# A change to a kernel

A Trainium2 kernel in raw Bass. Each change is traced through the code before it is run; then its result is given, and at the end why.

## The inputs

From the reference program:

~~~python
D_MODEL = 2048
BATCH = 1
SEQ = 256
DEPTH = 1
HEAD_DIM = 128
N_HEADS_TOTAL = D_MODEL // HEAD_DIM
N_HEADS_A = N_HEADS_TOTAL // 2
N_HEADS_B = N_HEADS_TOTAL - N_HEADS_A
DIFF_QK_DIM = HEAD_DIM // 2
WIDTH_A = N_HEADS_A * HEAD_DIM
WIDTH_B = N_HEADS_B * HEAD_DIM
MIX_WIDTH = WIDTH_A + WIDTH_B
IN_PROJ_WIDTH = 3 * WIDTH_A + 3 * WIDTH_B
DILATED_PATTERNS = ((128, 1), (512, 4), (2048, 16))
D_FF = -(-8 * D_MODEL // (3 * 256)) * 256
ROPE_THETA = 10000.0
RMS_EPS = 1e-6
Q_BLOCK = 128
MLSTM_HEADS = 8
MLSTM_QK_DIM = 128
MLSTM_V_DIM = 256
MLSTM_QK_WIDTH = MLSTM_HEADS * MLSTM_QK_DIM
MLSTM_V_WIDTH = MLSTM_HEADS * MLSTM_V_DIM
CHUNK = 64
CONV_WIDTH = D_MODEL
CONV_GROUPS = 16
CONV_K = 3
EPS = 1e-6
SPLIT_WIDTHS = (
    MLSTM_QK_WIDTH, MLSTM_QK_WIDTH,
    MLSTM_V_WIDTH, MLSTM_V_WIDTH, MLSTM_V_WIDTH,
    MLSTM_HEADS, MLSTM_HEADS,
    CONV_WIDTH, CONV_WIDTH, CONV_WIDTH, CONV_WIDTH,
    D_MODEL, D_MODEL,
)
IN_WIDTH = sum(SPLIT_WIDTHS)
def setup_inputs(seed=0):
    out = dict(first_inputs(seed))
    for name, value in second_inputs(seed + 1).items():
        if name != "x":
            out[name + "_2"] = value
    return out
def setup_inputs(seed=0):
    import zlib
    import numpy as np
    out = dict(_drawn_inputs(seed))
    spreads = {}
    factors = {'g_pre_attn': 3.55,
     'g_out_a': 4.558,
     'lambda_q1': 4.378,
     'lambda_k1': 8.0,
     'lambda_q2': 200.0,
     'g_subln_b': 6.363,
     'g_post_attn': 3.449,
     'g_pre_ffn': 2.77,
     'g_post_ffn': 3.972,
     'norm1_w_2': 6.491,
     'b_ada_2': 5.319,
     'headnorm_w_2': 200.0,
     'lambda_k2': 3.005}
    for name, (base, spread) in spreads.items():
        noise = np.random.default_rng([zlib.crc32(name.encode()), seed]).standard_normal(out[name].shape)
        drawn = base * np.exp(spread * noise) if base else spread * noise
        out[name] = __import__('jax').numpy.asarray(drawn.astype(out[name].dtype))
    for name, factor in factors.items():
        out[name] = (out[name] * factor).astype(out[name].dtype)
    return out
~~~

## The kernel

This version passes the check below. Parts that the changes do not touch are left out, as marked.

~~~python
import math
from collections import namedtuple
from contextlib import ExitStack
import numpy as np
import concourse.bass as bass
from concourse import mybir
F32 = mybir.dt.float32
F32R = mybir.dt.float32r
I32 = mybir.dt.int32
ALU = mybir.AluOpType
ACT = mybir.ActivationFunctionType
AX = mybir.AxisListType
RADD = bass.bass_isa.ReduceOp.add
P = 128
D = 2048
S = 256
NT = S // P
NK = D // P
HD = 128
NH = 8
QKD = 64
# ... lines 22 to 31 left out
BIG = 1e30
# ... lines 33 to 36 left out
ADA_CHUNKS, ADA_OF_C, ADA_FIRST = 144, 96, 32
# ... lines 38 to 40 left out
TWO_PI_2 = float(np.float32(np.floor((2 * math.pi - TWO_PI_1) * 2 ** 21) / 2 ** 21))
TWO_PI_3 = float(np.float32(2 * math.pi - TWO_PI_1 - TWO_PI_2))
# ... lines 43 to 53 left out
EARLY = 4
# ... lines 55 to 57 left out
def first_half(h):
    if h < 8 * EARLY:
        n, g = divmod(h, EARLY)
# ... lines 61 to 63 left out
def first_bank(g):
    return 2 * g if g < EARLY else 2 * (g % 2)
def is_direct(h):
    return h < 8 * EARLY and first_half(h)[0] in DIRECT
# ... lines 68 to 74 stand in the diff
            return i, at.index(h - off)
    return None
def v_at(h):
# ... lines 78 to 133 left out
class Section:
    def __init__(self, plan, name, body, n_iter, groups=0):
        self.name, self.body, self.n_iter, self.groups = name, body, n_iter, groups
# ... lines 137 to 140 left out
        self.chunk0, self.half0, self.ada0, self.group0 = plan.chunks, plan.halves, plan.ada, plan.groups
        self.items, half, ada = [], 0, 0
        slot_gain = [0] * RAWS
        for j, (kind, *what) in enumerate(body):
            slot = j % RAWS
            slot_gain[slot] += 16
            self.items.append(dict(kind=kind, what=what, slot=slot, j=j, half=half, ada=ada,
                                   landed=slot_gain[slot]))
            if kind == "W":
                half += 2
            else:
                ada += 1
        self.slot_gain = slot_gain
        self.landed0 = list(plan.landed)
        self.before = list(plan.last)
        n = n_iter
        plan.chunks += n * self.n_chunks
        plan.halves += n * self.n_halves
        plan.ada += n * self.n_ada
# ... lines 160 to 163 left out
    def freed(self, it, i):
        if it["kind"] == "W":
            return "W", self.half(i, it["half"]) + 2
        return "A", self.ada_chunk(i, it["ada"]) + 1
# ... lines 168 to 182 left out
class Plan:
    def __init__(self):
        self.chunks = self.halves = self.ada = self.groups = 0
# ... lines 186 to 194 stand in the diff
    return body
def ffn_body():
    body = []
    for c in range(11 * NK // 2):
        body.append(("W", c // 8, 2 * (c % 8)))
        if 5 * c // 11 != 5 * (c + 1) // 11:
            body.append(("A",))
    return body
def down_body():
    body = []
    for k in range(NKF):
        body.append(("W", k))
        if k < 36 and k % 3:
            body.append(("A",))
    return body
def make_plan():
# ... lines 211 to 217 left out
    add("second", [("W", g, k) for g in range(GROUPS_2) for k in range(0, NK, 4)], 1, groups=GROUPS_2)
    assert plan.ada == ADA_CHUNKS
    return secs
# ... lines 221 to 228 stand in the diff
    with ctx:
        ctx.enter_context(nc.allow_non_contiguous_dma(reason="256 positions as a column"))
        def sb(name, shape, dt=F32):
            return ctx.enter_context(nc.sbuf_tensor(name, shape, dt))
# ... lines 233 to 235 left out
        RAW = sb("RAW", [P, RAWS, 2048])
        HI = sb("HI", [P, HLS, 1024], F32R)
        LO = sb("LO", [P, HLS, 1024], F32R)
# ... lines 239 to 249 stand in the diff
        BIAS = sb("BIAS", [P, 2, 1024])
        C_ROW = BIAS[:].rearrange("p a b -> p (a b)")
        SMALL = sb("SMALL", [P, 224])
        WIFH = sb("WIFH", [P, NK, 16], F32R)
        WIFL = sb("WIFL", [P, NK, 16], F32R)
        POSI = sb("POSI", [P, NT], I32)
        RF = 20880
        R = sb("R", [P, RF])
        max_dram = nc.dram_tensor("max_rows", [MH, S], F32, kind="Internal").ap()
        mod_dram = nc.dram_tensor("mod_rows", [1, len(GATE_AT) * D], F32, kind="Internal").ap()
        POSF, RSTD, SQ, MEANSQ, ROOT = (SMALL[:, n:n + 2] for n in (0, 2, 4, 6, 8))
        LDOT, LEXP, LAM = SMALL[:, 10:12], SMALL[:, 12:14], SMALL[:, 14:15]
        MCOL = SMALL[:, 16:48].rearrange("p (g u h) -> p g u h", g=2, u=NT)
        MSQ, MROOT = SMALL[:, 48:64], SMALL[:, 64:80]
        HSQ, HROOT = SMALL[:, 80:112], SMALL[:, 112:144]
        DEN_A, DEN_B = SMALL[:, 144:145], SMALL[:, 145:146]
        NEG = lambda sc, n=1: SMALL[:, 146 + sc % 8:146 + sc % 8 + n]
        DEN = lambda sc, n=1: SMALL[:, 154 + sc % 8:154 + sc % 8 + n]
        RB0 = lambda e: SMALL[:, 162 + 2 * (e % 4):164 + 2 * (e % 4)]
        RA0 = lambda i: SMALL[:, 16 + 2 * i:18 + 2 * i]
        SQG = SMALL[:, 48:56].rearrange("p (u g) -> p u g", u=NT)
        B_IF = SMALL[0:2 * MH, 176:177]
        def region(at, *shape):
            n = int(np.prod(shape))
            assert at + n <= RF, (at, shape)
            v = R[:, at:at + n]
            if len(shape) == 2:
                return v.rearrange("p (a b) -> p a b", a=shape[0])
            if len(shape) == 3:
                return v.rearrange("p (a b c) -> p a b c", a=shape[0], b=shape[1])
            return v
        XN = region(0, NT, D)
        HT = region(4096, 4, 2 * S)
        JUNK = region(6144, 2048)
# ... lines 284 to 290 stand in the diff
        XT = region(4096, NK, S)
        JUNKX = region(8192, 2048)
        WHOLE = region(8192, 4, 1024)
# ... lines 294 to 307 left out
        OCB = region(20608, 2, HD)
        OCA = [region(14336 + 256 * n, NT, HD) for n in range(4)]
        GG = region(17024, 2048)
        YG = region(0, NT, D)
        FT = region(0, NKF, S)
# ... lines 313 to 315 left out
        YT = region(8208, NK, S)
# ... lines 317 to 325 left out
        QKT = region(19856, 512)
# ... lines 327 to 333 left out
        GG2 = region(4096, 2048)
        NORMF = region(6144, 2048)
        POST2 = region(0, 2, NT, 512)
# ... lines 337 to 343 stand in the diff
            qk_t qt_ready s_done neg_ready exp_done t_ready scaled attn_ready r_ready pt_t pt_ready pv_done o_done oc_ready ssq_done
            head_ms head_root mix_rstd mix_ready mix_t mtb_ready part_out wo_sq wo_out y0_ready
            gg_in post_done
# ... lines 347 to 364 left out
        FIRST_W = [it for it in secs["first"].items if it["kind"] == "W"]
# ... lines 366 to 372 left out
        def as_it_is(h):
            n, g = divmod(h, EARLY)
# ... lines 375 to 385 left out
        def _(sp):
            def load(sec, it, chunk):
                sp.dma_start(RAW[:, it["slot"], :], chunk).then_inc(landed[it["slot"]], 16)
            def ada_dma(sec, it):
                load(sec, it, w_mod[sec.ada_chunk(0, it["ada"])])
            def slot_wait(sec, it):
# ... lines 392 to 404 stand in the diff
            for it in sec.items:
                slot_wait(sec, it)
                if it["kind"] == "A":
                    ada_dma(sec, it)
                    continue
                load(sec, it, w_ffn[it["half"] // 2])
            sec = secs["down"]
            for it in sec.items:
                slot_wait(sec, it)
                if it["kind"] == "A":
                    ada_dma(sec, it)
                    continue
                load(sec, it, w_down[it["what"][0]])
            sp.wait_ge(s.ada_step, ADA_OF_C)
            sec = secs["second"]
            for it in sec.items:
                g, k = it["what"]
                _, at = source_of(g)
                if k == 0 and g < PROJ_B:
                    if g >= 4:
                        sp.wait_ge(s.group_out, left(g - 4))
                    sp.dma_start(BIAS4[:, g % 4, :], b_in_2[0:1, at:at + 512].to_broadcast([P, 512]))\
                      .then_inc(bias_in[g % 4], 16)
                freed = sec.slot_free(0, it)
                sp.wait_ge(s.lo_ready if freed[0] == "W" else s.ada_step, freed[1])
                load(sec, it, w_second[it["half"] // 2])
            for n, (u, cols) in enumerate(((0, slice(0, 1024)), (0, slice(1024, 2048)), (1, slice(0, 512)), (1, slice(512, 1280)))):
                sp.wait_ge(s.out_ready, n + 1)
                sp.dma_start(out[0, u * P:(u + 1) * P, cols], X[:, u, cols]).then_inc(s.out_done, 16)
            sp.wait_ge(s.out_done, 80)
        @block.gpsimd
        def _(pool):
            def gate_rows(n, rows):
                v = mod_dram[:, n * D:(n + 1) * D]
                pool.wait_ge(s.gate_ready, n + 1)
# ... lines 440 to 446 stand in the diff
            pool.dma_start(MASKB, k_mask_b).then_inc(s.mask_in, 16)
            pool.wait_ge(s.s_done, 16)
            gate_rows(0, GGA)
            pool.wait_ge(s.post_done, 4)
            pool.dma_start(C_ROW_2, c_rows[1:2, :].to_broadcast([P, D])).then_inc(s.c_2_in, 16)
# ... lines 452 to 454 left out
            pool.dma_start(WIF, w_gates.rearrange("p (k n) -> p k n", k=NK)).then_inc(s.m_in, 16)
            pool.dma_start(B_IF, b_gates).then_inc(s.m_in, 16)
# ... lines 457 to 461 left out
            for n in range(MH):
                pool.dma_start(MAXB[:, n, :], max_dram[n:n + 1, :].to_broadcast([P, S])).then_inc(s.max_in, 16)
            pool.wait_ge(s.hat_ready, 4)
            gate_rows(2, GG2)
            pool.dma_start(NORMF, normf_w_2[None, :].to_broadcast([P, D])).then_inc(s.normf_in, 16)
        @block.scalar
        def _(act):
            link = chain(act, s.act_chain)
            def hi_half(sec, i, it, hf):
# ... lines 471 to 474 left out
                if is_direct(h):
                    wait(act, s.half_used, h + 1 - 4 * EARLY // len(DIRECT))
                    act.activation(as_it_is(h), whole, ACT.Copy).then_inc(s.hi_ready, 1)
                    return
                wait(act, s.half_used, h + 1 - HLS)
                act.activation(HI[:, (it["half"] + hf) % HLS, :], whole, ACT.Copy).then_inc(s.hi_ready, 1)
# ... lines 481 to 486 left out
            def down_halves():
                sec = secs["down"]
                for it in sec.items:
                    if it["kind"] != "W":
# ... lines 491 to 494 left out
                    act.activation(XH[:, k % 4, :], FT[:, k, :], ACT.Copy).then_inc(s.xs_hi, 1)
                    for hf in range(2):
                        if k == 1 and hf == 1:
                            group_evac(10)
                        hi_half(sec, 0, it, hf)
                    if k == 3:
# ... lines 501 to 506 stand in the diff
                    act.activation(junk, src_of(u), ACT.Square, accum_out=SQ[:, u:u + 1]).then_inc(s.sq_done, 1)
            squares.done = 0
            def root(v):
                act.wait_ge(s.ms_ready, v + 1)
                act.activation(ROOT, MEANSQ, ACT.Sqrt).then_inc(s.root_ready, 1)
            def root_table():
                act.activation(SMALL[:, 174:175], ONES[:, 0:1], ACT.Sqrt)
# ... lines 514 to 520 left out
            def piece_squares(u, n, done):
                act.wait_ge(s.post_done, done)
                act.activation(next_junk(), X[:, u, 1024 * n:1024 * n + 1024], ACT.Square, accum_out=SQP[:, u, n:n + 1])\
                   .then_inc(s.sq_done, 1)
            def modulate(t, n, us):
# ... lines 526 to 529 left out
                for kk in range(2):
                    k = 2 * n + kk
                    m = act.activation(modulated(n, us)[:, kk, :], turned_to(t, n, us)[:, kk, :], ACT.Identity,
                                       bias=MOD[:, MOD_AT[t] + k:MOD_AT[t] + k + 1], scale=SCALE[:, k:k + 1])
                m.then_inc(s.pair_out, 1)
                act.wait_ge(s.pair_out, no)
                act.activation(XH[:, 2 * n:2 * n + 2, positions_of(us)], modulated(n, us), ACT.Copy).then_inc(s.xh_ready, 1)
# ... lines 537 to 558 stand in the diff
                               ACT.Copy).then_inc(s.xt_out, 1)
            def tables():
                act.wait_ge(s.lam_ready, 1)
                act.activation(SIN, SIN, ACT.Sin).then_inc(s.cs_done, 1)
                act.activation(COS, COS, ACT.Sin).then_inc(s.cs_done, 1)
                act.activation(LEXP, LDOT, ACT.Exp).then_inc(s.cs_done, 1)
            sec = secs["first"]
            def x_pair(n):
# ... lines 567 to 569 left out
                for k in (2 * n, 2 * n + 1):
                    link(act.activation(XT[:, k, :], XT[:, k, :], ACT.Identity, bias=MOD[:, 2 * k:2 * k + 1], scale=SCALE[:, k:k + 1]))
                act.activation(XH[:, 2 * n:2 * n + 2, :], XT[:, 2 * n:2 * n + 2, :], ACT.Copy).then_inc(s.xh_ready, 1)
            def v_evac(i):
# ... lines 574 to 576 left out
                act.activation(VO[:, :, at:at + 512], PS[:, first_bank(g):first_bank(g) + 2, :], ACT.Copy).then_inc(s.v_out, 1)
            def qk_evac(i, t):
                act.wait_ge(s.qk_t, 2 * i + t + 1)
                scale = 1.0 if i % 2 else -float(QKD if i < 4 else HD) ** -0.5
                act.activation(QT[i][:, 2 * t:2 * t + 2, :], PS[:, qk_turn_bank(i), :].rearrange("p (k t) -> p k t", t=S), ACT.Copy,
                               scale=scale).then_inc(s.qt_ready, 1)
            def unit_exps(e):
                nk = P * (unit(e)[1] + 1)
                act.wait_ge(s.neg_ready, e + 1)
                for sc in (2 * e, 2 * e + 1):
                    act.activation(PX[:, sc % 4, 0:nk], PX[:, sc % 4, 0:nk], ACT.Exp, bias=NEG(sc), scale=-1.0,
                                   accum_out=DEN(sc)).then_inc(s.exp_done, 1)
            def unit_second_map(e):
# ... lines 590 to 592 left out
                act.activation(px, px, ACT.Copy, scale=RB0(e)[:, 1:2]).then_inc(s.scaled, 1)
            def unit_pt(e):
# ... lines 595 to 597 left out
                act.activation(PT[:, 6 + e % 2, 0:nk], PS[:, 6, 0:nk], ACT.Copy).then_inc(s.pt_ready, 1)
            def unit_out(e):
# ... lines 600 to 602 left out
                act.activation(VO[:, u, 1024 + head * HD:1024 + head * HD + HD], PS[:, 7, 0:HD], ACT.Copy, scale=RB0(e)[:, 0:1])\
# ... lines 604 to 615 left out
            def dilated_pt(i):
                act.wait_ge(s.pt_t, 16 + i + 1)
                act.wait_ge(s.pv_done, 16)
                act.activation(PT[:, i, :], PS[:, 6, 0:384], ACT.Copy).then_inc(s.pt_ready, 1)
# ... lines 620 to 631 left out
            def head_root(n, slots):
                act.wait_ge(s.head_ms, n + 1)
                v = HROOT.rearrange("p (u h) -> p u h", u=NT)[:, :, slots]
                act.activation(v, v, ACT.Sqrt, scale=1.0 / 65536).then_inc(s.head_root, 1)
# ... lines 636 to 643 left out
            def mtb_evac(t):
                act.wait_ge(s.mix_t, t + 1)
                act.activation(MTB[:, 2 * t:2 * t + 2, :], PS[:, 4, :].rearrange("p (k t) -> p k t", t=S), ACT.Copy,
                               scale=MIXC[:, 1:2]).then_inc(s.mtb_ready, 1)
            def mixb_hi(t):
                act.wait_ge(s.half_used, 88 + 4 + t + 1)
                act.wait_ge(s.mtb_ready, t + 1)
                act.activation(XH[:, 8 + 2 * t:10 + 2 * t, :], MTB[:, 2 * t:2 * t + 2, :], ACT.Copy).then_inc(s.xh_ready, 1)
            def mixa_hi(b):
                act.wait_ge(s.half_used, 88 + 2 * b + 2)
                act.wait_ge(s.mix_t, 5 + b)
                act.activation(XH[:, 4 * b:4 * b + 4, :], PS[:, 4:6, :].rearrange("p b (k t) -> p (b k) t", t=S), ACT.Copy,
                               scale=MIXC[:, 0:1]).then_inc(s.xh_ready, 1)
            def part_evac():
                act.wait_ge(s.half_used, 100)
                act.activation(PART, PS[:, 0:2, :], ACT.Copy).then_inc(s.part_out, 1)
# ... lines 660 to 717 left out
            act.wait_ge(s.mixc_ready, 1)
            act.wait_ge(s.xt_out, 4)
            for h in range(sec.n_halves + 4):
# ... lines 721 to 723 left out
                    hi_half(sec, 0, FIRST_W[0], 0)
                    hi_half(sec, 0, FIRST_W[0], 1)
                if h < 8 * EARLY and h % EARLY == 0:
# ... lines 727 to 733 stand in the diff
                sec = secs["ffn"]
                out_squares(3, 3, PS[:, 0:2, :], 128, (0,))
                root_of(0, ROOT_OUT[0][0])
# ... lines 737 to 783 left out
            for it in sec.items:
# ... lines 785 to 787 left out
                for hf in range(2):
# ... lines 789 to 796 left out
                    if h == 20:
                        act.wait_ge(s.c_2_in, 16)
                        act.activation(C_ROW_2, C_ROW_2, ACT.Silu).then_inc(s.cact_ready, 1)
# ... lines 800 to 806 left out
            def exp_m():
                act.wait_ge(s.sum_m, 1)
                act.activation(ROWE, ROWE, ACT.Exp, scale=-1.0).then_inc(s.en_ready, 1)
            def m_exp(n):
                act.wait_ge(s.w_x, n + 1)
                for u, v in enumerate((WX[:, 0:256], WX[:, 256:384])):
                    act.activation(v, v, ACT.Exp, scale=-1.0, bias=MCOL[:, 0, u, n:n + 1]).then_inc(s.w_e, 1)
            def conv_last_tap(k):
                act.wait_ge(s.conv_t, k // 4 + 1)
                wait(act, s.conv_ready, k - 1)
                act.activation(CONV_Y[:, k % 2, :], UCT[:, k % 4, :], ACT.Copy, scale=COL[:, 80 + k:81 + k]).then_inc(s.conv_y, 1)
# ... lines 818 to 841 left out
            def last_merged_out():
                act.wait_ge(s.merge_t, 1)
                act.activation(YT[:, 12:16, :], PS[:, 4:6, :].rearrange("p b (k t) -> p (b k) t", t=S),
                               ACT.Copy).then_inc(s.mt_ready, 1)
# ... lines 846 to 851 left out
            def split_pair_hi(g, n):
# ... lines 853 to 863 left out
                act.activation(XH[:, 2 * n:2 * n + 2, :], stationary(g, n), ACT.Copy).then_inc(s.xh_ready, 1)
            def beside(h):
                if h == 4:
                    act.wait_ge(s.m_in, 48)
                    act.activation(WIFH[:], WIF, ACT.Copy).then_inc(s.wif_hi, 1)
# ... lines 869 to 907 left out
            act.wait_ge(s.rstd_ready, 2)
            act.wait_ge(s.x_normf, 4)
            v = X[:, 1, 1280:2048]
            act.activation(v, v, ACT.Copy, scale=RSTD[:, 1:2]).then_inc(s.last_ready, 1)
# ... lines 912 to 914 left out
        def _(pe):
            def products(ready, slot, slot_k, bank_of, first, last, rows=range(NT)):
# ... lines 917 to 923 left out
                pe.wait_ge(s.lo_ready, ready)
# ... lines 925 to 937 left out
            def narrow_low(sec, h, n, bank, stop, us):
                pe.wait_ge(s.lo_ready, sec.half(0, h) + 1)
# ... lines 940 to 958 left out
            def down_products():
# ... lines 960 to 969 left out
                for it in sec.items:
                    if it["kind"] != "W" or it["what"][0] < 2:
# ... lines 972 to 988 left out
            def turn(src):
                for b in range(4):
                    for kk in range(4):
                        k = 4 * b + kk
                        for u in range(NT):
                            at = (kk % 2) * S + u * P
                            m = pe.transpose(PS[:, 2 * b + kk // 2, at:at + P], src[:, u, k * P:(k + 1) * P], IDENT[:])
                    m.then_inc(s.src_t, 1)
            def turn_pair(t, n, us, rows):
                pe.wait_ge(s.rows_normed, rows)
                if n >= 4:
                    pe.wait_ge(s.pair_out, turn_no(t, n - 4, 1))
                for kk in range(2):
                    for i, u in enumerate(us):
# ... lines 1003 to 1009 stand in the diff
            used = [0]
            def bank_7_free():
                wait(pe, s.o_done, used[0])
            sec = secs["first"]
            def qk_turn(i, t):
# ... lines 1015 to 1018 left out
                for kk in range(2):
                    for u in range(NT):
                        cols = slice((2 * t + kk) * P, (2 * t + kk + 1) * P)
                        m = pe.transpose(PS[:, qk_turn_bank(i), kk * S + u * P:kk * S + (u + 1) * P], QKY[i % 2][:, u, cols], IDENT[:])
                m.then_inc(s.qk_t, 1)
            def unit_score(e):
                head, u = unit(e)
                j, rows, nk = head // 2, slice(QKD * (head % 2), QKD * (head % 2) + QKD), P * (u + 1)
# ... lines 1027 to 1034 left out
            def unit_turn(e):
# ... lines 1036 to 1039 left out
                for kk in range(u + 1):
                    m = pe.transpose(PS[:, 6, kk * P:(kk + 1) * P], PX[:, 2 * e % 4, kk * P:(kk + 1) * P], IDENT[:])
                m.then_inc(s.pt_t, 1)
            def unit_pv(e):
                head, u = unit(e)
                at = 1024 + head * HD
# ... lines 1046 to 1049 left out
                for kk in range(u + 1):
                    m = pe.matmul(PS[:, 7, 0:HD], PT[:, 6 + e % 2, kk * P:(kk + 1) * P], VO[:, kk, at:at + HD], start=kk == 0,
# ... lines 1052 to 1277 left out
        def _(dve):
            link = chain(dve, s.dve_chain)
            def split_half(sec, i, it, hf):
                h = sec.half(i, it["half"] + hf)
                dve.wait_ge(s.hi_ready, h + 1)
                if is_direct(h):
                    dve.memset(SMALL[:, 175:176], 0.0).then_inc(s.lo_ready, 1)
                    return
                slot = (it["half"] + hf) % HLS
                dve.tensor_tensor(LO[:, slot, :], RAW[:, it["slot"], hf * 1024:(hf + 1) * 1024],
                                  HI[:, slot, :].bitcast(F32), ALU.subtract).then_inc(s.lo_ready, 1)
            def ada_chunk(sec, it):
                a = sec.ada_chunk(0, it["ada"])
                w = RAW[:, it["slot"], :]
                dve.wait_ge(landed[it["slot"]], sec.landed(0, it))
                if a == ADA_OF_C:
                    dve.wait_ge(s.cact_ready, 2)
                dve.tensor_tensor_reduce(w, w, C_ROW if a < ADA_OF_C else C_ROW_2, 1.0, 0.0, ALU.mult, ALU.add,
# ... lines 1296 to 1301 left out
            def gate(n):
                v = MOD[:, GATE_AT[n]:GATE_AT[n] + NK]
                dve.wait_ge(s.ada_step, GATE_AT[n] + NK)
                add = dve.tensor_tensor(v, v, BCOL[:, GATE_AT[n]:GATE_AT[n] + NK], ALU.add)
# ... lines 1306 to 1309 left out
                dve.tensor_tensor(v, v, COL[:, 114 + 16 * n:130 + 16 * n], ALU.mult).then_inc(s.gate_ready, 1)
# ... lines 1311 to 1315 left out
            def turn(rows, columns, part):
                for a, b in part:
                    m = dve.transpose(columns(b, a), rows(a, b))
# ... lines 1319 to 1321 left out
            def f_turn(g, part):
# ... lines 1323 to 1325 left out
                columns = FT[:, 4 * g:4 * g + 4, :].rearrange("p k (u t) -> p u k t", u=NT)
                m = turn(lambda a, b: rows[q32(a), :, :, q32(b)], lambda b, a: columns[q32(b), :, :, q32(a)], BLOCKS[part:part + 1])
# ... lines 1328 to 1344 left out
            def mean_square(u, parts):
                link(dve.tensor_reduce(SQ[:, u:u + 1], parts, AX.X, ALU.add))
                dve.tensor_scalar(MEANSQ[:, u:u + 1], SQ[:, u:u + 1], 1.0 / D, EPS, ALU.mult, ALU.add).then_inc(s.ms_ready, 1)
# ... lines 1348 to 1350 left out
            def normed_rows(us, cols):
                for u in us:
                    m = dve.tensor_scalar(XN[:, u, cols], X[:, u, cols], RSTD[:, u:u + 1], None, ALU.mult)
                m.then_inc(s.rows_normed, 1)
            def residual_piece(src, u, n):
                cols = slice(1024 * n, 1024 * n + 1024)
# ... lines 1357 to 1410 left out
            def to_second():
                def out_part(u, n):
                    cols = slice(1024 * n, 1024 * n + 1024)
                    dve.tensor_tensor(YG[:, u, cols], PS[:, 4 * u + 2 * n:4 * u + 2 * n + 2, :].rearrange("p c n -> p (c n)"),
                                      GG[:, cols], ALU.mult).then_inc(s.wo_out, 1)
# ... lines 1416 to 1454 left out
                turned_low(1, 3, (0, 1))
                first_split(secs["second"], 3)
            link(dve.memset(ONES[:], 1.0))
# ... lines 1458 to 1464 stand in the diff
                dve.wait_ge(s.sq_done, 2)
# ... lines 1466 to 1473 stand in the diff
                for quarter, dst in ((0.0, SIN), (0.25, COS)):
                    link(dve.tensor_scalar(ANK, ANG, 1.0 / (2 * math.pi), quarter, ALU.mult, ALU.add))
                    link(dve.tensor_scalar(ANK, ANK, ROUND, None, ALU.add))
# ... lines 1477 to 1483 left out
            def lambdas():
                dve.wait_ge(s.attn_in, 64)
                link(dve.tensor_tensor_reduce(LAMJ, LAMV[:, 0, :], LAMV[:, 1, :], 1.0, 0.0, ALU.mult, ALU.add, LDOT[:, 0:1]))
                dve.tensor_tensor_reduce(LAMJ, LAMV[:, 2, :], LAMV[:, 3, :], 1.0, 0.0, ALU.mult, ALU.add, LDOT[:, 1:2])\
                   .then_inc(s.lam_ready, 1)
            def first_scale(n):
                v = MOD[:, 4 * n:4 * n + 4]
                dve.wait_ge(s.ada_step, 4 * n + 4)
                link(dve.tensor_tensor(v, v, BCOL[:, 4 * n:4 * n + 4], ALU.add))
                dve.scalar_tensor_tensor(out=SCALE[:, 2 * n:2 * n + 2], in0=MOD[:, 4 * n + 1:4 * n + 4:2], scalar=1.0,
                                         in1=COL[:, 2 * n:2 * n + 2], op0=ALU.add, op1=ALU.mult).then_inc(s.mod_ready, 1)
# ... lines 1495 to 1510 left out
            def rope(i):
                g = QK_GROUPS[i]
                if i == 0:
                    dve.wait_ge(s.cs_done, 3)
                    link(dve.tensor_tensor(LAM, LEXP[:, 0:1], LEXP[:, 1:2], ALU.subtract))
                    link(dve.tensor_scalar(LAM, LAM, LAMBDA_INIT, -1.0, ALU.add, ALU.mult))
                half, tab = (QKD // 2, 64) if i < 4 else (HD // 2, 0)
                heads = 256 // half
                dve.wait_ge(s.half_used, 29 + g if g < EARLY else 8 * g + 8)
# ... lines 1520 to 1522 left out
                def halves(v):
                    v = v.rearrange("p u (h e) -> p u h e", e=2 * half)
                    return v[:, :, :, 0:half], v[:, :, :, half:2 * half]
# ... lines 1526 to 1540 left out
            def unit_max(e):
                u = unit(e)[1]
                nk = P * (u + 1)
                if e == 0:
                    dve.wait_ge(s.mask_in, 32)
# ... lines 1546 to 1596 left out
            def out_gain(n, g, u=0):
                cols = slice(512 * g, 512 * g + 512)
                gain = GGA[:, cols].unsqueeze(1).to_broadcast([P, NT, 512])
                bank = 2 if g == 1 else 0
                if g == 3:
                    dve.wait_ge(s.wo_sq, 2 * n + 1 + u)
                    dve.tensor_tensor(VO[:, u, cols], PS[:, bank + u, :], GGA[:, cols], ALU.mult).then_inc(s.wo_out, 1)
                    return
                dve.wait_ge(s.wo_sq, 2 * n + 2)
                if g == 0:
                    dve.tensor_tensor(VO[:, :, cols], VO[:, :, cols], gain, ALU.mult).then_inc(s.wo_out, 1)
                else:
                    dve.tensor_tensor(VO[:, :, cols], PS[:, bank:bank + 2, :], gain, ALU.mult).then_inc(s.wo_out, 1)
# ... lines 1610 to 1655 left out
                if h == 129:
                    dve.wait_ge(s.xh_ready, 8)
                    modulation(1)
# ... lines 1659 to 1672 stand in the diff
                    h = it["half"] + hf
                    if h < 8 * EARLY and h % EARLY == 0:
                        x_low(h // EARLY)
# ... lines 1676 to 1683 left out
            for it in sec.items:
                if it["kind"] == "A":
# ... lines 1686 to 1745 left out
            def m_turn(n, part):
# ... lines 1747 to 1751 left out
                columns = QKT.rearrange("p (a u t) -> p u a t", a=2, u=NT)
# ... lines 1753 to 1755 left out
            def conv_turn(j, part):
# ... lines 1757 to 1760 left out
                columns = dst.rearrange("p k (u t) -> p u k t", u=NT)
# ... lines 1762 to 1765 left out
            def ha_turn(i, part):
                if part == 0:
                    dve.wait_ge(s.ha_ready, i + 1)
                for u in range(NT):
                    rows = V2[:, u, 2 * i:2 * i + 2, 0:MV].rearrange("p h (k c) -> p h k c", c=P)
                    columns = QK2[:, :, 512 * i:512 * i + 512].rearrange("p h (k t) -> p h k t", t=S)[:, :, :, u * P:u * P + P]
# ... lines 1772 to 1775 left out
            def merge_turn(i, part):
# ... lines 1777 to 1779 left out
                columns = YT[:, 4 * i:4 * i + 4, :].rearrange("p k (u t) -> p u k t", u=NT)
# ... lines 1781 to 1814 left out
            def leave(g):
                y = PS[:, bank_of(g):bank_of(g) + 2, :]
                dve.wait_ge(s.half_used, sec.half(0, 8 * g + 8))
                if g >= OUT_2:
                    i = g - OUT_2
                    cols = slice(512 * i, 512 * i + 512)
# ... lines 1821 to 1824 left out
                    dve.tensor_tensor(X[:, :, cols], X[:, :, cols], POST2[:, i % 2], ALU.add).then_inc(s.rows_2, 1)
# ... lines 1826 to 1938 left out
            def last_rows(u):
                g, cols = GROUPS_2 - 1, slice(1536, 2048)
# ... lines 1941 to 1945 left out
                dve.tensor_tensor(POST2[:, 1, u], PS[:, bank_of(g) + u, :], GG2[:, cols], ALU.mult).then_inc(s.group_out, 1)
# ... lines 1947 to 1956 left out
                if u:
                    dve.reciprocal(RSTD[:, 1:2], ROOT[:, 1:2]).then_inc(s.rstd_ready, 1)
                    dve.wait_ge(s.rstd_ready, 2)
                    dve.wait_ge(s.x_normf, 4)
                else:
                    link(dve.reciprocal(RSTD[:, 0:1], ROOT[:, 0:1]))
                    dve.wait_ge(s.x_normf, 3)
                for cols in ((slice(0, 1024), slice(1024, 2048)), (slice(0, 512), slice(512, 1280)))[u]:
                    v = X[:, u, cols]
                    dve.tensor_scalar(v, v, RSTD[:, u:u + 1], None, ALU.mult).then_inc(s.out_ready, 1)
            for u in range(NT):
                last_rows(u)
_INS = ["x", "lambda_q1", "lambda_k1", "lambda_q2", "lambda_k2", "b_in_2",
        "normf_w_2"]
def laid_out(inputs):
    w = {name: np.asarray(inputs[name])[0] for name in ("w_ada", "w_ada_2", "w_in", "w_out", "w_gate", "w_up", "w_down", "w_in_2",
# ... lines 1973 to 1975 left out
    def chunks(pieces):
        return np.stack([np.concatenate(p, axis=2).reshape(P, 2048) for p in pieces])
    turned = [w[name].T.reshape(-1, P, D) for name in ("w_ada", "w_ada_2")]
    def in_turn(a, b):
        return np.concatenate([np.stack([a[0:NK], a[NK:2 * NK]], axis=1).reshape(-1, *a.shape[1:]), a[2 * NK:], b])
    def first():
        for n in range(16):
            yield [np.concatenate([rows(w["w_in"][:, W_IN_COLS[g]:W_IN_COLS[g] + 512], 2 * k, 2)
                                   for g, k, *_ in (first_half(2 * n), first_half(2 * n + 1))], axis=1)]
# ... lines 1985 to 1998 left out
    def columns(*vectors):
        return np.concatenate([np.asarray(v).reshape(-1, P).T for v in vectors], axis=1)
    b_ada, b_ada_2 = (np.asarray(inputs[name])[0].reshape(-1, P) for name in ("b_ada", "b_ada_2"))
    return {"w_mod": in_turn(*turned), "w_first": chunks(first()), "w_ffn": chunks(ffn()),
            "w_down": w["w_down"].reshape(NKF, P, 2048), "w_second": chunks(second()),
# ... lines 2004 to 2012 stand in the diff
    causal = k <= q
    count = causal * ((q - k <= 128) * 1 + ((q - k) % 4 == 0) + ((q - k) % 16 == 0))
    mask_a = np.where(count > 0, -np.log(np.maximum(count, 1)), BIG)
    mask_b = np.where(causal, 0.0, BIG)
# ... lines 2017 to 2025 stand in the diff
    from concourse.bass_utils import run_bass_kernel_spmd as _run
    nc = _bacc.Bacc("TRN2", target_bir_lowering=False, num_devices=1)
    arrays, args = {}, {}
    for name, a in [(n, inputs[n]) for n in _INS] + list(laid_out(inputs).items()) + list(constants().items()):
        a = np.ascontiguousarray(a)
        arrays[f"in_{name}"] = a
        args[name] = nc.dram_tensor(f"in_{name}", a.shape, mybir.dt.from_np(a.dtype), kind="ExternalInput").ap()
    args["out"] = nc.dram_tensor("out_dram", (1, S, D), F32, kind="ExternalOutput").ap()
    build(nc, **args)
    r = _run(nc, [arrays], core_ids=[0])
    return r.results[0]["out_dram"]
~~~

## The check

Each version is built for the chip and then run in the instruction-level simulator with its race detector on. The run must end, and the outputs must be finite and agree with the reference within bounds. A version can fail by a data race, a semaphore race, a deadlock, NaN or inf, wrong values, a read of memory that it has not written, or a refusal by the build. The simulator fills memory that was never written with NaN and refuses most reads of bytes that still belong to an earlier tile.

## Change 1, to the kernel above

~~~diff
--- before.py
+++ after.py
@@ -68,7 +68,7 @@
 def qk_turn_bank(i):
     return 3 if i < 3 else 6 if i == 3 else 4
 ROPE_AT = [31, 33, 35, 37, 59, 67, 75, 83]
-QK_TURN_AT = [(33, 34), (35, 36), (37, 38), (39, 40), (58, 60), (66, 68), (74, 76), (82, 84)]
+QK_TURN_AT = [(32, 33), (34, 35), (37, 38), (39, 40), (58, 60), (66, 68), (74, 76), (82, 84)]
 def qk_turn_at(h, off):
     for i, at in enumerate(QK_TURN_AT):
         if h - off in at:
@@ -186,9 +186,10 @@
         self.landed = [0] * RAWS
         self.last = [None] * RAWS
 def first_body():
-    body = []
+    body = [("A",)] * 4
     for n in range(8):
-        body += [("A",)] * 4 + [("W", 2 * n), ("W", 2 * n + 1)]
+        ahead = [("A",)] * (2 if n < 7 else 0)
+        body += ahead + [("W", 2 * n)] + ahead + [("W", 2 * n + 1)]
     for c in range(16, 64):
         body.append(("W", c))
         body += [("A",)] * ADA_BEHIND.count(c)
@@ -221,8 +222,8 @@
 def turned_at(h):
     g, part = divmod(h - 22, 16)
     return (g, part) if 0 <= g < 11 else None
-def build(nc, x, c_rows, pos_cols, cols, bias_cols, lambda_q1, lambda_k1, lambda_q2, lambda_k2,
-          b_in_2, normf_w_2, w_mod, w_first, w_ffn, w_down, w_second, w_gates, b_gates, k_ident, k_inv, k_mask_a, k_mask_b,
+def build(nc, x, c_rows, pos_cols, smalls, lambda_q1, lambda_k1, lambda_q2, lambda_k2,
+          b_in_2, normf_w_2, w_mod, w_first, w_ffn, w_down, w_second, w_gates, b_gates, k_mask_a, k_mask_b,
           k_mask_m, out):
     secs = make_plan()
     ctx = ExitStack()
@@ -239,11 +240,10 @@
         XH = sb("XH", [P, NK, S], F32R)
         XL = sb("XL", [P, NK, S], F32R)
         X = sb("X", [P, NT, D])
-        IDENT = sb("IDENT", [P, P])
-        COL = sb("COL", [P, 146])
+        SMALLS = sb("SMALLS", [P, 514])
+        COL, BCOL, IDENT, INV = SMALLS[:, 0:146], SMALLS[:, 146:290], SMALLS[:, 290:418], SMALLS[:, 418:514]
         COL2 = COL[:, 96:114]
         MOD = sb("MOD", [P, ADA_CHUNKS])
-        BCOL = sb("BCOL", [P, ADA_CHUNKS])
         SCALE = sb("SCALE", [P, NK])
         MIXC = sb("MIXC", [P, 2])
         ONES = sb("ONES", [P, 1])
@@ -284,7 +284,6 @@
         C_ROW_2 = region(13312, 2048)
         ANG = region(16640, NT, 96)
         ANK = region(16832, NT, 96)
-        INV = region(17024, 96)
         LAMV = region(17120, 4, 64)
         LAMJ = region(17376, 64)
         VO = region(0, NT, 2048)
@@ -337,7 +336,7 @@
         JUNK2 = region(8208, 512)
         SQP = SMALL[:, 170:174].rearrange("p (u n) -> p u n", u=NT)
         SQ2 = SMALL[:, 176:184].rearrange("p (u i) -> p u i", u=NT)
-        names = """small_in c_in ident_in x_in mixc_ready cact_ready attn_in pos_in mask_in cs_done lam_ready
+        names = """small_in c_in x_in x_in_1 row_1 mixc_ready cact_ready attn_in pos_in mask_in cs_done lam_ready
             ada_step gate_ready gate_out c_2_in mod_ready first_rows hi_ready lo_ready half_used group_out
             sq_done ms_ready root_ready rstd_ready rows_normed src_t xt_out pair_t pair_out xh_ready x_ready
             act_chain dve_chain qk_out v_out qk_ready
@@ -392,13 +391,15 @@
                 freed = sec.slot_free(0, it)
                 if freed is not None:
                     sp.wait_ge(s.lo_ready if freed[0] == "W" else s.ada_step, freed[1])
+            sp.dma_start(C_ROW, c_rows[0:1, :].to_broadcast([P, D])).then_inc(s.c_in, 16)
             sec = secs["first"]
             for it in sec.items:
                 slot_wait(sec, it)
                 if it["kind"] == "A":
                     ada_dma(sec, it)
                     if it["j"] == 0:
-                        sp.dma_start(X[:], x[0].rearrange("(u p) d -> p u d", p=P)).then_inc(s.x_in, 16)
+                        for u in range(NT):
+                            sp.dma_start(X[:, u, :], x[0, u * P:(u + 1) * P, :]).then_inc((s.x_in, s.x_in_1)[u], 16)
                     continue
                 load(sec, it, w_first[it["what"][0]])
             sec = secs["ffn"]
@@ -440,7 +441,7 @@
                 pool.dma_start(v[0].rearrange("(t p) -> p t", p=P), MOD[:, GATE_AT[n]:GATE_AT[n] + NK]).then_inc(s.gate_out, 16)
                 pool.wait_ge(s.gate_out, 16 * n + 16)
                 pool.dma_start(rows, v.to_broadcast([P, D])).then_inc(s.gg_in, 16)
-            pool.wait_ge(s.x_in, 16)
+            pool.wait_ge(s.x_in, 32)
             for n, v in enumerate((lambda_q1, lambda_k1, lambda_q2, lambda_k2)):
                 pool.dma_start(LAMV[:, n, :], v.to_broadcast([P, QKD])).then_inc(s.attn_in, 16)
             pool.dma_start(MASKA, k_mask_a).then_inc(s.mask_in, 16)
@@ -501,6 +502,7 @@
                         root_table()
             def squares(src_of, junk):
                 for u in range(NT):
+                    act.wait_ge((s.x_in, s.x_in_1)[u], 16)
                     if u:
                         act.wait_ge(s.sq_done, squares.done)
                     squares.done += 1
@@ -537,22 +539,16 @@
             def first_hi(sec, h):
                 later = [it for it in sec.items if it["kind"] == "W"]
                 hi_half(sec, 0, later[h // 2], h % 2)
-            act.dma_start(C_ROW, c_rows[0:1, :].to_broadcast([P, D])).then_inc(s.c_in, 16)
+            act.dma_start(SMALLS[:], smalls).then_inc(s.small_in, 16)
             act.dma_start(POSI[:], pos_cols).then_inc(s.pos_in, 16)
-            act.dma_start(INV, k_inv.to_broadcast([P, 96])).then_inc(s.pos_in, 16)
-            act.dma_start(COL[:], cols).then_inc(s.small_in, 16)
-            act.dma_start(BCOL[:], bias_cols).then_inc(s.small_in, 16)
-            act.dma_start(IDENT[:], k_ident).then_inc(s.ident_in, 16)
             act.wait_ge(s.c_in, 16)
             act.activation(C_ROW, C_ROW, ACT.Silu).then_inc(s.cact_ready, 1)
             act.wait_ge(s.dve_chain, 1)
             root_table()
-            act.wait_ge(s.x_in, 16)
             squares(lambda u: X[:, u, :], JUNKX)
             root(0)
             act.wait_ge(s.rstd_ready, 1)
-            act.activation(XN[:, 0, :], X[:, 0, :], ACT.Copy, scale=RSTD[:, 0:1])
-            act.activation(XN[:, 1, :], X[:, 1, :], ACT.Copy, scale=RSTD[:, 1:2]).then_inc(s.rows_normed, 1)
+            act.activation(XN[:, 0, :], X[:, 0, :], ACT.Copy, scale=RSTD[:, 0:1]).then_inc(s.rows_normed, 1)
             for b in range(4):
                 act.wait_ge(s.src_t, b + 1)
                 act.activation(XT[:, 4 * b:4 * b + 4, :], PS[:, 2 * b:2 * b + 2, :].rearrange("p b (k t) -> p (b k) t", t=S),
@@ -727,7 +723,7 @@
                     x_pair(h // EARLY)
                 if 2 <= h < sec.n_halves:
                     hi_half(sec, 0, FIRST_W[h // 2], h % 2)
-                if h == 5:
+                if h == 14:
                     tables()
                 beside_first(h)
             def to_ffn():
@@ -1003,7 +999,8 @@
                         m = pe.transpose(turned_to(t, n, us)[:, kk, i * P:(i + 1) * P], XN[:, u, (2 * n + kk) * P:(2 * n + kk + 1) * P],
                                          IDENT[:])
                 m.then_inc(s.pair_t, 1)
-            pe.wait_ge(s.ident_in, 16)
+            pe.wait_ge(s.small_in, 16)
+            pe.wait_ge(s.row_1, 1)
             pe.wait_ge(s.rows_normed, 1)
             turn(XN)
             pe.wait_ge(s.xt_out, 4)
@@ -1458,7 +1455,7 @@
             dve.wait_ge(s.cact_ready, 1)
             sec = secs["first"]
             def first_columns():
-                dve.wait_ge(s.small_in, 32)
+                dve.wait_ge(s.small_in, 16)
                 dve.tensor_copy(MIXC[:, 0:1], COL2[:, 16:17])
                 dve.tensor_scalar(MIXC[:, 1:2], COL2[:, 17:18], 1.0 - LAMBDA_INIT, None, ALU.mult).then_inc(s.mixc_ready, 1)
             def first_rstd():
@@ -1466,8 +1463,10 @@
                 dve.tensor_scalar(MEANSQ, SQ, 1.0 / D, EPS, ALU.mult, ALU.add).then_inc(s.ms_ready, 1)
                 dve.wait_ge(s.root_ready, 1)
                 dve.reciprocal(RSTD, ROOT).then_inc(s.rstd_ready, 1)
+                dve.wait_ge(s.rstd_ready, 1)
+                dve.tensor_scalar(XN[:, 1, :], X[:, 1, :], RSTD[:, 1:2], None, ALU.mult).then_inc(s.row_1, 1)
             def angles():
-                dve.wait_ge(s.pos_in, 32)
+                dve.wait_ge(s.pos_in, 16)
                 link(dve.tensor_copy(POSF, POSI[:]))
                 for u in range(NT):
                     link(dve.tensor_scalar(ANG[:, u, :], INV, POSF[:, u:u + 1], None, ALU.mult))
@@ -1659,14 +1658,14 @@
             for it in sec.items:
                 if it["kind"] == "A":
                     ada_chunk(sec, it)
-                    if it["j"] == 1:
+                    if it["ada"] == 1:
+                        first_columns()
                         first_rstd()
-                    if it["j"] == 2:
+                    if it["ada"] == 13:
                         angles()
-                        first_columns()
                     if it["ada"] < ADA_FIRST and it["ada"] % 4 == 3:
                         first_scale(it["ada"] // 4)
-                    if it["j"] == 6:
+                    if it["ada"] == 9:
                         lambdas()
                     continue
                 for hf in range(2):
@@ -2004,9 +2003,13 @@
             "w_gates": rows(w["w_in_2"][:, GATES_AT:GATES_AT + 16], 0, NK).reshape(P, 16 * NK),
             "b_gates": np.asarray(inputs["b_in_2"])[0, GATES_AT:GATES_AT + 16].reshape(16, 1),
             "c_rows": np.concatenate([np.asarray(inputs[n]).reshape(1, D) for n in ("c", "c_2")]), "pos_cols": np.asarray(inputs["positions"]).reshape(NT, P).T,
-            "cols": columns(*(inputs[n] for n in ("g_pre_attn", "g_pre_ffn", "norm1_w_2", "conv_w_2", "headnorm_w_2", "g_out_a",
+            "smalls": np.concatenate([columns(*(inputs[n] for n in ("g_pre_attn", "g_pre_ffn", "norm1_w_2", "conv_w_2", "headnorm_w_2", "g_out_a",
                                                   "g_subln_b", "g_post_attn", "g_post_ffn"))),
-            "bias_cols": in_turn(b_ada, b_ada_2).T}
+                                      in_turn(b_ada, b_ada_2).T, np.eye(P), np.repeat(inverse_frequencies(), P, axis=0)],
+                                     axis=1).astype(np.float32)}
+def inverse_frequencies():
+    return np.concatenate([(np.float32(10000.0) ** (-np.arange(n, dtype=np.float32) / np.float32(n))).astype(np.float32)
+                           for n in (HD // 2, QKD // 2)])[None, :]
 def constants():
     q = np.arange(S)[:, None]
     k = np.arange(S)[None, :]
@@ -2017,9 +2020,7 @@
     halves = lambda m: np.concatenate([m[0:P, 0:P], m[P:S, :]], axis=1).astype(np.float32)
     later = np.where(k[:, :] >= q, 0.0, BIG)
     mask_m = np.concatenate([later[0:P, :], later[0:P, 0:P]], axis=1).astype(np.float32)
-    inv = [(np.float32(10000.0) ** (-np.arange(n, dtype=np.float32) / np.float32(n))).astype(np.float32)
-           for n in (HD // 2, QKD // 2)]
-    return {"k_ident": np.eye(P, dtype=np.float32), "k_inv": np.concatenate(inv)[None, :], "k_mask_a": halves(mask_a),
+    return {"k_mask_a": halves(mask_a),
             "k_mask_b": halves(mask_b), "k_mask_m": mask_m}
 def kernel(**inputs):
     import concourse.bacc as _bacc
~~~

### Trace

1. The hunks, in order.
 - `QK_TURN_AT`: the turns of i=0 and i=1 move to steps (32,33) and (34,35), on PSUM bank 3.
 - `first_body`: four A items come first, then two A before each W.
 - `build` signature: `cols`, `bias_cols`, `k_ident` and `k_inv` give way to `smalls`.
 - SBUF: a `SMALLS` tile [P, 514] holds COL, BCOL, IDENT and INV as views.
 - `INV` leaves region R.
 - Names: `ident_in` goes, `x_in_1` and `row_1` come.
 - SP: loads C_ROW, and loads X as two DMAs on `x_in` and `x_in_1`.
 - Pool: its wait on `x_in` goes from 16 to 32.
 - `squares`: gains a wait per row.
 - ACT head: one SMALLS DMA, and the second XN row is removed.
 - `tables()`: moves from h 5 to h 14.
 - PE: waits `small_in` 16 and `row_1` 1.
 - DVE: `small_in` 16, `pos_in` 16, an XN row 1 product, and new positions for first_columns, angles and lambdas.
 - Host arrays: rebuilt to match.

2. QK turns. `ROPE_AT[0]` is 31 and the first turn is now at step 32. The early rope waits `half_used` 29+g, at most 32, which halves 0 to 31 supply. Could step 32 wait for something PE makes only later? Not from that wait. What frees bank 3, which is group 1's upper bank (`first_bank(1)` = 2, so banks 2 and 3), lies in `QK_GROUPS` and in the waits at lines 1015 to 1018, which are left out. This stays unsettled.

3. `first_body`. The A count is 4 + 7·4 = 32, equal to 8·4, and there are still 16 W before c=16, so the later items keep their j. The order is A0–A3, A4 A5 W0 A6 A7 W1, A8 A9 W2 A10 A11 W3, A12 A13 W4 A14 A15 W5, and at n=7 just W14 W15. Does pair n's scale precede its use? Half h=4n lies in W(2n). For n=1, A7 comes before W1 and the use is at W2. For n=7, A31 comes before W13 and the use is at W14. Slots and landed counts are recomputed from the body by `slot = j % RAWS` and `slot_gain`, so SP and DVE use the same numbers.

4. SMALLS. 146+144+128+96 = 514, and the views 0:146, 146:290, 290:418 and 418:514 match the order of the host concatenation. The frequency row is repeated to 128 rows and the result is cast to float32. Growth is 96 floats, or 384 bytes per partition. One DMA gives `small_in` 16. First readers: DVE `first_columns` waits `small_in` 16 at ada 1. `first_scale(0)` reads BCOL at ada 3, after it. INV is read in `angles` at ada 13, also after it. PE waits `small_in` 16 before using IDENT. POSI is now the only DMA on `pos_in`, so 16 is right. These close.

5. C_ROW. The SP DMA increments `c_in` by 16. ACT waits `c_in` 16 and runs Silu. DVE waits `cact_ready` 1 before any chunk. The writer and both readers are ordered.

6. X and XN. `(s.x_in, s.x_in_1)[u]` gives `x_in` 16 from row 0 and `x_in_1` 16 from row 1. ACT's `squares` waits `x_in` 16 for u=0 and `x_in_1` 16 for u=1, so each read follows its own landing. DVE waits `sq_done` 2, which ACT gives after both rows landed, so the new DVE read of X[:, 1, :] is ordered. RSTD is written by the reciprocal, and DVE then does `dve.wait_ge(s.rstd_ready, 1)`. The Trainium skill's Vector engine page says that a same-engine read after a write needs a semaphore, and this wait supplies it. ACT writes XN row 0 and increments `rows_normed`. PE waits for both that and `row_1`. All operands are SBUF float32 on legal engines.

7. `tables()` against `angles()`. ACT waits only `lam_ready` 1 and then applies Sin to SIN and COS. Lambdas now run at ada 9 and angles at ada 13, so `lam_ready` no longer covers angles. Is SIN read too early? ACT reaches h 14 only after `x_pair(3)` at h 12, which needs SCALE for pair 3. `first_scale(3)` runs at ada 15, behind angles on DVE, and increments `mod_ready`. The wait inside `x_pair` is in lines 567 to 569, left out, so this order is probable from the printed lines, not proved. It matters only if lambdas finish.

8. Pool's wait. The new line is `pool.wait_ge(s.x_in, 32)`. Who supplies 32? SP issues the X load once, at `it["j"] == 0`, with NT = 256 // 128 = 2 trips. Trip u=0 selects `s.x_in` and adds 16; trip u=1 selects `s.x_in_1` and adds 16. So `x_in` ends at 16 and `x_in_1` at 16. Could another instruction add to `x_in`? No other printed line increments it. The earlier kernel met its printed `x_in` waits at 16 from one DMA, and the diff adds no other increment. The wait asks for the sum of two DMAs that were put on two semaphores. Pool stops here.

9. What depends on Pool. The four LAMV DMAs come after that wait, each adding 16 to `attn_in`, and so do the mask DMAs. DVE at ada 9 calls `lambdas()`, whose first line is `dve.wait_ge(s.attn_in, 64)`. `attn_in` stays at 0, so DVE stops in the block of n=1, before W2. No later `lo_ready` or `ada_step` arrives. SP runs out of free RAW slots, and ACT finds no `mod_ready` 3 for `x_pair(2)`, which needs ada 11. ACT never reaches h 14, so the doubt of step 7 is not met. Step 2's turns at half 32 are not met either.

10. Before the stop, are there any races? Up to ada 9, DVE touches RAW slots, MOD, SCALE, SQ, RSTD and XN row 1. ACT touches C_ROW, JUNKX, XN row 0, XT, HI and XH. PE turns XN after both row semaphores. Nothing there is unordered in the printed lines.

11. Weighing. The missing 16 on `x_in` holds on every schedule and stops Pool before its first DMA, then DVE at ada 9, then the rest. The bank 3 question and the SIN order lie beyond that point. The forecast is a hang: Pool waits for ever on `x_in` 32.

Verdict before the run: it deadlocks (chance of passing: 3 in 100).

### Result

The version deadlocked.

~~~text
DeadlockException: Deadlock detected!
simulate(): machine quiescent with 20 timeline(s) still parked — deadlock:
  core 0 I-1236: parked on SemWait { wait: SyncWait { sync_type: semaphore, id: 110, ant_name: Some("x_in"), wait_mode: sem_ge_imm, wait_value: Some(32), wait_reg: None }, receive_overhead_ns: 8 }
  core 0 I-1332: parked on SemWait { wait: SyncWait { sync_type: semaphore, id: 124, ant_name: Some("mod_ready"), wait_mode: sem_ge_imm, wait_value: Some(3), wait_reg: None }, receive_overhead_ns: 8 }
  core 0 I-16654: parked on SemWait { wait: SyncWait { sync_type: semaphore, id: 115, ant_name: Some("attn_in"), wait_mode: sem_ge_imm, wait_value: Some(64), wait_reg: None }, receive_overhead_ns: 7 }
[cut]
~~~

## Why change 1 failed

Another version passed the same check. Against the failing version:

~~~diff
--- before.py
+++ after.py
@@ -252,6 +252,7 @@
         SMALL = sb("SMALL", [P, 224])
         WIFH = sb("WIFH", [P, NK, 16], F32R)
         WIFL = sb("WIFL", [P, NK, 16], F32R)
+        READ = sb("READ", [P, 8 * EARLY])
         POSI = sb("POSI", [P, NT], I32)
         RF = 20880
         R = sb("R", [P, RF])
@@ -441,7 +442,7 @@
                 pool.dma_start(v[0].rearrange("(t p) -> p t", p=P), MOD[:, GATE_AT[n]:GATE_AT[n] + NK]).then_inc(s.gate_out, 16)
                 pool.wait_ge(s.gate_out, 16 * n + 16)
                 pool.dma_start(rows, v.to_broadcast([P, D])).then_inc(s.gg_in, 16)
-            pool.wait_ge(s.x_in, 32)
+            pool.wait_ge(s.x_in_1, 16)
             for n, v in enumerate((lambda_q1, lambda_k1, lambda_q2, lambda_k2)):
                 pool.dma_start(LAMV[:, n, :], v.to_broadcast([P, QKD])).then_inc(s.attn_in, 16)
             pool.dma_start(MASKA, k_mask_a).then_inc(s.mask_in, 16)
@@ -1278,7 +1279,7 @@
                 h = sec.half(i, it["half"] + hf)
                 dve.wait_ge(s.hi_ready, h + 1)
                 if is_direct(h):
-                    dve.memset(SMALL[:, 175:176], 0.0).then_inc(s.lo_ready, 1)
+                    dve.memset(READ[:, h:h + 1], 0.0).then_inc(s.lo_ready, 1)
                     return
                 slot = (it["half"] + hf) % HLS
                 dve.tensor_tensor(LO[:, slot, :], RAW[:, it["slot"], hf * 1024:(hf + 1) * 1024],
~~~

`pool.wait_ge(s.x_in, 32)` can never be met. SP now loads X in two DMAs with `.then_inc((s.x_in, s.x_in_1)[u], 16)`, once, at `it["j"] == 0`. With NT = 2, row 0 adds 16 to `x_in` and row 1 adds 16 to `x_in_1`, so each ends at 16.

The Pool queue stops at that wait (I-1236), ahead of its four LAMV DMAs. `attn_in` therefore stays at 0, and DVE parks at `dve.wait_ge(s.attn_in, 64)` in `lambdas()`, called after ada chunk 9 (I-16654). `first_scale(2)`, which runs at ada 11, never raises `mod_ready` to 3, and that is the value I-1332 waits for, likely in ACT's `x_pair(2)`.

The repair's hunk 2 changes the wait to `pool.wait_ge(s.x_in_1, 16)`, which the second DMA meets. This cures the stall. In the earlier kernel one DMA filled all of X and the wait asked for 16.

The deciding rule is the arithmetic of the code: a wait must not ask for more than its own semaphore receives. A chip would hang too, since the Trainium skill's page on hangs names unsatisfiable semaphore waits as a cause. That run is not run.

The trace in hindsight. Step 8 decided it: 16 on `x_in` against a wait of 32. Step 9's chain agrees with all three printed waits, `x_in` 32, `attn_in` 64 and `mod_ready` 3.

Step 1 is false in "then two A before each W": the code has `(2 if n < 7 else 0)`, so W14 and W15 have none before them, as step 3 lists.

Steps 2 and 7 rested on left-out lines. The deadlock settles neither bank 3 nor the order of SIN. The version that passed keeps both the earlier turns and `tables()` at h 14, so neither failed in its simulator run. The trace named no second fault.

To carry over. When one DMA load is split over two semaphores, recount every waiter on the old semaphore, on every engine, against what that one semaphore still receives.
